# A change to a kernel

A Trainium2 kernel in Tile. Each change is traced through the code before it is run; then its result is given, and at the end why.

## The inputs

From the reference program:

~~~python
D_MODEL = 1024
BATCH = 1
SEQ = 1024
DEPTH = 1
MIX_WIDTH = D_MODEL
CONV_WIDTH = MIX_WIDTH // 2
FFT_WIDTH = MIX_WIDTH - CONV_WIDTH
GROUP_DIM = 64
CONV_HEADS = CONV_WIDTH // GROUP_DIM
FFT_GROUPS = FFT_WIDTH // GROUP_DIM
IN_PROJ_WIDTH = 3 * CONV_WIDTH + FFT_WIDTH
CONV_K = 3
MEM_LEN = 256
XATTN_HEADS = 4
XATTN_HEAD_DIM = D_MODEL // XATTN_HEADS
N_EXPERTS = 32
TOP_K = 4
D_EXPERT = D_MODEL
SWIGLU_LIMIT = 7.0
SWIGLU_ALPHA = 1.702
ROW_BLOCK = 128
EPS = 1e-5
kernel_name = "hymba_conv_fnet_xmem_moe_encoder"
_drawn_inputs = setup_inputs
def setup_inputs(seed: int = 0) -> dict:
    key = jax.random.key(seed)
    ks = jax.random.split(key, 24)
    f32 = jnp.float32
    def nrm(k, shape, scale):
        return jax.random.normal(k, shape, f32) * scale
    def gain(k, shape):
        return 1.0 + 0.02 * jax.random.normal(k, shape, f32)
    L = DEPTH
    return {
        "x": nrm(ks[0], (BATCH, SEQ, D_MODEL), 1.0),
        "mem": nrm(ks[1], (BATCH, MEM_LEN, D_MODEL), 1.0),
        "norm_mix": gain(ks[2], (L, D_MODEL)),
        "w_in": nrm(ks[3], (L, D_MODEL, IN_PROJ_WIDTH), D_MODEL ** -0.5),
        "conv_w": nrm(ks[4], (L, CONV_K, CONV_WIDTH), CONV_K ** -0.5),
        "g_conv_out": gain(ks[5], (L, CONV_WIDTH)),
        "g_fft_out": gain(ks[6], (L, FFT_WIDTH)),
        "w_out": nrm(ks[7], (L, MIX_WIDTH, D_MODEL), MIX_WIDTH ** -0.5),
        "norm_xattn": gain(ks[8], (L, D_MODEL)),
        "norm_mem": gain(ks[9], (L, D_MODEL)),
        "w_q": nrm(ks[10], (L, D_MODEL, D_MODEL), D_MODEL ** -0.5),
        "w_k": nrm(ks[11], (L, D_MODEL, D_MODEL), D_MODEL ** -0.5),
        "w_v": nrm(ks[12], (L, D_MODEL, D_MODEL), D_MODEL ** -0.5),
        "w_o": nrm(ks[13], (L, D_MODEL, D_MODEL), D_MODEL ** -0.5),
        "norm_ffn": gain(ks[14], (L, D_MODEL)),
        "w_router": nrm(ks[15], (L, D_MODEL, N_EXPERTS), D_MODEL ** -0.5),
        "b_router": nrm(ks[16], (L, N_EXPERTS), 0.01),
        "w_gate_up": nrm(ks[17], (L, N_EXPERTS, D_MODEL, 2 * D_EXPERT), D_MODEL ** -0.5),
        "b_gate_up": nrm(ks[18], (L, N_EXPERTS, 2 * D_EXPERT), 0.02),
        "w_down": nrm(ks[19], (L, N_EXPERTS, D_EXPERT, D_MODEL), D_EXPERT ** -0.5),
        "b_down": nrm(ks[20], (L, N_EXPERTS, D_MODEL), 0.02),
        "norm_final": gain(ks[21], (D_MODEL,)),
    }
def setup_inputs(seed=0):
    import zlib
    import numpy as np
    out = dict(_drawn_inputs(seed))
    spreads = {}
    factors = {'norm_xattn': 6.783,
     'norm_mem': 4.567,
     'b_gate_up': 20.724,
     'b_down': 23.789,
     'norm_final': 7.56,
     'norm_ffn': 5.135,
     'b_router': 6.892}
    for name, (base, spread) in spreads.items():
        noise = np.random.default_rng([zlib.crc32(name.encode()), seed]).standard_normal(out[name].shape)
        drawn = base * np.exp(spread * noise) if base else spread * noise
        out[name] = __import__('jax').numpy.asarray(drawn.astype(out[name].dtype))
    for name, factor in factors.items():
        out[name] = (out[name] * factor).astype(out[name].dtype)
    return out
~~~

## The kernel

This version passes the check below. Parts that the changes do not touch are left out, as marked.

~~~python
from contextlib import ExitStack
import numpy as np
import concourse.bass as bass
import concourse.tile as tile
from concourse import mybir
from concourse.bass import ds
from concourse._compat import with_exitstack
F32 = mybir.dt.float32
F32R = mybir.dt.float32r
BF16 = mybir.dt.bfloat16
I32 = mybir.dt.int32
U32 = mybir.dt.uint32
AF = mybir.ActivationFunctionType
ALU = mybir.AluOpType
AX = mybir.AxisListType
P = 128
S = 1024
D = 1024
KT = D // P
H2 = 512
HF = 256
NE = 32
ESTR = S + P
EPS = 1e-5
LIMIT = 7.0
ALPHA = 1.702
N64 = 2
N32 = 18
STATIC = NE - 1
EARLY = 6
NBLK = 64
RAWS = 9
HELD = 6
AHEAD = 4
V_GMIX, V_GXA, V_GMEM, V_GFFN, V_GC, V_GF, V_CW = 0, 8, 16, 24, 32, 36, 40
C_ID, C_TRI, C_COS, C_SIN, C_ALT = 0, 128, 256, 384, 512
def rem_rows(r):
    if r < N64 or r == STATIC:
        return 64
    return 32 if r < N32 else 0
def rank_order():
    heavy, light = list(range(N32)), list(range(N32, STATIC))
    n, nl = len(heavy) + len(light), len(light)
    order = [STATIC]
    for i in range(n):
        order.append(light.pop(0) if (i + 1) * nl // n > i * nl // n else heavy.pop(0))
    return order
@with_exitstack
def kernel_body(ctx: ExitStack, tc: tile.TileContext, A, out, dbg=None):
    nc = tc.nc
    PS = bass.MemoryType.PSUM
    cp = ctx.enter_context(tc.tile_pool(name="cp", bufs=1))
    dp = ctx.enter_context(tc.tile_pool(name="dp", bufs=1, space=bass.MemoryType.DRAM))
    mp = ctx.enter_context(tc.tile_pool(name="mp", bufs=1))
    mmp = ctx.enter_context(tc.tile_pool(name="mmp", bufs=4, space=PS))
    tpp = ctx.enter_context(tc.tile_pool(name="tpp", bufs=2, space=PS))
    smp = ctx.enter_context(tc.tile_pool(name="smp", bufs=2, space=PS))
    ordered = ExitStack()
    ordered.enter_context(tc.manual_schedule())
    def mm_bank(name="mm"):
        return mmp.tile([P, H2], F32, name=name, tag="mm")
    def tp_bank(name="tp"):
        return tpp.tile([P, H2], F32, name=name, tag="tp")
    def sm_bank(name="sm"):
        return smp.tile([P, H2], F32, name=name, tag="sm")
    def s8(name, shape, dt=F32):
        return mp.tile(list(shape), dt, name=name, tag="s8", bufs=20)
    def s4(name, shape, dt=F32):
        return mp.tile(list(shape), dt, name=name, tag="s4", bufs=7)
    def t2(name, shape=(P, H2), dt=F32):
        return mp.tile(list(shape), dt, name=name, tag="t2", bufs=6)
    def small(name, shape, dt=F32, bufs=1):
        return mp.tile(list(shape), dt, name=name, bufs=bufs)
    def dump(name, ap):
        if dbg and name in dbg:
            nc.gpsimd.dma_start(out=dbg[name], in_=ap)
    def f(ap):
        return ap.bitcast(F32)
    def rsqrt(dst, v, tmp):
        nc.vector.tensor_scalar(tmp.bitcast(I32), v.bitcast(I32), 1, None, op0=ALU.logical_shift_right)
        nc.vector.tensor_scalar(dst.bitcast(I32), tmp.bitcast(I32), -1.0, float(0x5F3759DF), op0=ALU.mult, op1=ALU.add)
        for _ in range(3):
            nc.vector.scalar_tensor_tensor(tmp, dst, v, dst, op0=ALU.mult, op1=ALU.mult)
            nc.vector.tensor_scalar(tmp, tmp, -0.5, 1.5, op0=ALU.mult, op1=ALU.add)
            nc.vector.tensor_tensor(dst, dst, tmp, op=ALU.mult)
    def split(src, dh, dl, scale=None):
        if scale is None:
            nc.scalar.activation(dh, src, AF.Copy)
            nc.vector.tensor_tensor(dl, src, f(dh), op=ALU.subtract)
        else:
            nc.scalar.activation(dh, src, AF.Copy, scale=scale)
            nc.vector.scalar_tensor_tensor(dl, src, scale, f(dh), op0=ALU.mult, op1=ALU.subtract)
    fill = []
    def mm3(ps, pairs, start=True, stop=True):
        n = len(pairs)
        for i, ((lh, ll), (rh, rl)) in enumerate(pairs):
            nc.tensor.matmul(ps, lh, rh, start=start and i == 0, stop=False)
            nc.tensor.matmul(ps, lh, rl, start=False, stop=False)
            nc.tensor.matmul(ps, ll, rh, start=False, stop=stop and i == n - 1)
            if fill:
                fill.pop(0)()
    def sum_cols(srcs):
        b = sm_bank("colps")
        k = 0
        for src in srcs:
            for j in range(src.shape[-1] // P):
                def one(k=k, s=src[:, j * P:(j + 1) * P]):
                    nc.tensor.matmul(b[:, k:k + 1], s, ones[:, 0:1], start=True, stop=True)
                fill.append(one)
                k += 1
        return b[:, :k]
# ... lines 112 to 124 left out
    def rms_diag(c):
        k = c.shape[-1]
        dg = t2("dg")
        nc.vector.tensor_tensor(dg[:, :k * P].rearrange("p (k t) -> p k t", k=k), ident[:, None, :].to_broadcast([P, k, P]),
                                c[:, :, None].to_broadcast([P, k, P]), op=ALU.mult)
        return dg[:, :k * P]
    def rms_row(dg, dst):
        ps = sm_bank("rowps")[:, :dg.shape[-1]]
        nc.tensor.matmul(ps, ones, dg, start=True, stop=True)
        nc.scalar.activation(dst, ps, AF.Copy)
    def sq_acc(src, acc, first, eng=nc.vector):
        n = src.shape[-1]
        if first:
            nc.scalar.activation(acc, src, AF.Square)
        else:
            q = t2("sq")
            nc.scalar.activation(q[:, :n], src, AF.Square)
            eng.tensor_tensor(acc, acc, q[:, :n], op=ALU.add)
    acc_d = dp.tile([S + P, D], F32, name="acc_d")
    h_d = dp.tile([S + P, D], F32, name="h_d")
    x1_d = dp.tile([2, KT, P, H2], F32, name="x1_d")
    tab_d = dp.tile([NE * ESTR, 2], I32, name="tab_d")
    ov_d = dp.tile([NBLK, 2], I32, name="ov_d")
    hs = [slice(h * H2, (h + 1) * H2) for h in range(2)]
# ... lines 149 to 156 left out
    def load_w(n, pieces=1, between=None):
        while len(raws) < min(n, len(specs)):
            src, kt = specs[len(raws)]
            raw = s4("wraw", [P, kt, S // kt])
            m = kt // pieces
            for q in range(pieces):
                nc.sync.dma_start(out=raw[:, q * m:(q + 1) * m], in_=src[:, q * m:(q + 1) * m])
                if between:
                    between(q)
            raws.append(raw)
    def split_part(raw, t, q, m):
        split(raw[:, q * m:(q + 1) * m], t[0][:, q * m:(q + 1) * m], t[1][:, q * m:(q + 1) * m])
    def new_part(i):
        kt = raws[i].shape[1]
        parts.append((s4("wh", [P, kt, S // kt], F32R), s4("wl", [P, kt, S // kt], F32R)))
        return parts[-1]
    def split_w(n):
        while len(parts) < min(n, len(specs)):
            i = len(parts)
            split_part(raws[i], new_part(i), 0, raws[i].shape[1])
    def next_w(ahead=1):
        i = used[0]
        used[0] += 1
        load_w(i + 2 + ahead)
        split_w(i + 1 + ahead)
        return parts[i]
    vec = cp.tile([P, 52], F32, name="vec")
    nc.scalar.dma_start(out=vec, in_=A["vec"])
    cst = cp.tile([P, 2 * P], F32, name="cst")
    ident = cst[:, C_ID:C_ID + P]
    ones = cp.tile([P, P], F32, name="ones")
    nc.vector.memset(ones, 1.0)
    nc.scalar.activation(ones[:, 0:1], ones[:, 0:1], AF.Copy)
    brt = cp.tile([P, NE], F32, name="brt")
    iot = cp.tile([P, NE], F32, name="iot")
    iote = cp.tile([P, NE], F32, name="iote")
    ioti = cp.tile([P, NE], I32, name="ioti")
    tri = cp.tile([P, P], BF16, name="tri")
    oneb = cp.tile([P, P], BF16, name="oneb")
    msum = cp.tile([P, NE], F32, name="msum")
    msb = cp.tile([P, NE], BF16, name="msb")
    tokid = cp.tile([P, 8], I32, name="tokid")
    eid = cp.tile([64, 8], F32, name="eid")
    jd = cp.tile([P, 2], F32, name="jd")
    def consts():
        nc.scalar.dma_start(out=brt, in_=A["b_router"].partition_broadcast(P))
        nc.scalar.dma_start(out=eid, in_=A["eid"])
        nc.scalar.dma_start(out=jd, in_=A["jd"])
        nc.gpsimd.iota(ioti, pattern=[[1, NE]], base=0, channel_multiplier=0)
        nc.gpsimd.iota(tokid, pattern=[[P, 8]], base=P, channel_multiplier=1)
        nc.vector.tensor_copy(iot, ioti)
        nc.vector.tensor_scalar(iote, iot, float(ESTR), None, op0=ALU.mult)
        nc.vector.tensor_copy(tri, cst[:, C_TRI:C_TRI + P])
        nc.vector.memset(oneb, 1.0)
        nc.vector.memset(msum, 0.0)
        nc.vector.memset(msb, 0.0)
# ... lines 213 to 216 left out
    def xk(h, k):
        return xh[h][k // 4][:, k % 4, :], xl[h][k // 4][:, k % 4, :]
    def load_x(h, g):
        for q in range(4):
            nc.sync.dma_start(out=xraw[h][g][:, q, :], in_=A["xT"][h, g * 4 + q])
    def split_x(h, kk):
        g, k = kk // 4, kk % 4
        split(xraw[h][g][:, k, :], xh[h][g][:, k, :], xl[h][g][:, k, :], scale=vec[:, V_GMIX + kk:V_GMIX + kk + 1])
    def sum_x(h, kk, sx):
        sq_acc(xraw[h][kk // 4][:, kk % 4, :], sx, kk == 0)
    def z_mm(w, h, bank=mm_bank):
        ps = bank()
        mm3(ps, [((w[0][:, k, :], w[1][:, k, :]), xk(h, k)) for k in range(KT)])
        return ps
    uT = [s8(f"uT{h}", [P, 4, H2]) for h in range(2)]
    def u_out(ps, ct, h):
        nc.vector.tensor_tensor(uT[h][:, ct, :], ps, row1[:, h, :], op=ALU.mult)
# ... lines 234 to 247 left out
    pu = [z_mm(w0, 0)]
# ... lines 249 to 278 left out
    AB = []
# ... lines 280 to 309 left out
    def fold_pe(ct):
        if not AB:
            AB.extend([[s8(f"ab{i}{q}", [P, 4, H2], F32R) for q in range(2)] for i in range(2)])
        th, tl = folds[ct][:, :4, :], folds[ct][:, 4:, :]
        for i in range(2):
            ps = mm_bank()
            for j in range(4):
                s = slice((j % 2) * P, (j % 2 + 1) * P)
                mm3(ps[:, j * P:(j + 1) * P], [((th[:, 2 * i + j // 2, s], tl[:, 2 * i + j // 2, s]),
                                                (chd[:, i, 0, :], chd[:, i, 1, :]))])
            split(ps, AB[i][0][:, ct, :], AB[i][1][:, ct, :])
# ... lines 321 to 354 left out
    def nothing():
        pass
    def fold_first():
        for i in range(2):
            split(cs[i], chd[:, i, 0, :], chd[:, i, 1, :])
        fold_dve(0)
    def fold_next(ct):
        def go():
            fold_pe(ct)
            if ct < 3:
                fold_dve(ct + 1)
        return go
    dtab = []
    def dft_tables():
        dtab.extend([s8("dth", [P, 8, HF], F32R), s8("dtl", [P, 8, HF], F32R)])
        for i in range(4):
            raw = t2("dtr")
            nc.sync.dma_start(out=raw, in_=A["dft"][:, i * H2:(i + 1) * H2])
            rv = raw.rearrange("p (a b) -> p a b", a=2)
            split(rv, dtab[0][:, 2 * i:2 * i + 2, :], dtab[1][:, 2 * i:2 * i + 2, :])
# ... lines 375 to 378 left out
    def mem_k(k):
        return mraw[0][:, k, :] if k < 4 else mraw[k // 2 - 1][:, k % 2, :]
    def load_mem():
        mraw.append(s4("memr", [P, 4, HF]))
        nc.sync.dma_start(out=mraw[0], in_=A["memT"][:, 0:4, :])
        for g in range(2):
            mraw.append(t2("memr2", [P, 2, HF]))
            nc.sync.dma_start(out=mraw[1 + g], in_=A["memT"][:, 4 + 2 * g:6 + 2 * g, :])
    mem = {}
    def mem_squares():
        mq = mem["q"] = t2("mq", [P, 2, HF])
        for k in range(KT):
            nc.scalar.activation(mq[:, min(k, 1), :], mem_k(k), AF.Square)
            if k:
                nc.vector.tensor_tensor(mq[:, 0, :], mq[:, 0, :], mq[:, 1, :], op=ALU.add)
    def mem_rms():
        mem["r"] = rms_diag(rms_cols(sum_cols([mem["q"][:, 0, :]]), D))
    def mem_norm():
        mq = mem["q"]
        rms_row(mem["r"], mq[:, 1, :])
        for k in range(KT):
            nc.vector.scalar_tensor_tensor(mem_k(k), mem_k(k), vec[:, V_GMEM + k:V_GMEM + k + 1], mq[:, 1, :],
                                           op0=ALU.mult, op1=ALU.mult)
# ... lines 402 to 405 left out
    def seq_mm(ct):
        sb = []
        for i in range(2):
            ps = mm_bank()
            for j in range(2):
                mm3(ps[:, j * HF:(j + 1) * HF],
                    [((AB[i][0][:, ct, (2 * j + nt) * P:(2 * j + nt + 1) * P], AB[i][1][:, ct, (2 * j + nt) * P:(2 * j + nt + 1) * P]),
                      (dtab[0][:, (2 * i + j) * 2 + nt, :], dtab[1][:, (2 * i + j) * 2 + nt, :])) for nt in range(2)])
            sb.append(ps)
        return sb
# ... lines 416 to 447 left out
    def mem_mm():
        wh, wl = next_w()
        ps = tp_bank()
        mm3(ps[:, :HF], [((wh[:, k, :], wl[:, k, :]), (mh[:, k, :], ml[:, k, :])) for k in range(KT)])
        return ps
    def mem_out(j, ps):
        if j < KT:
            split(ps[:, :HF], kth[:, j, :], ktl[:, j, :])
        else:
            nc.scalar.activation(vT[:, j - KT, :], ps[:, :HF], AF.Copy)
    sq = {0: sq0[0], 1: sq0[1]}
    ps = {}
# ... lines 460 to 462 left out
        ps[j] = mem_mm()
# ... lines 464 to 501 left out
    def logit_scale():
        rs = rms_cols(sum_cols(row4), D, 256.0)
        nrs = small("nrs", [P, 8])
        nc.vector.tensor_scalar(nrs, rs, -1.0, None, op0=ALU.mult)
        sc.extend([rs, nrs])
    pT, late = [], []
    def flush():
        while late:
            late.pop(0)()
# ... lines 511 to 513 left out
        for hh in range(2):
# ... lines 515 to 527 left out
        st = small("st", [P, 8], bufs=4)
# ... lines 529 to 550 left out
            def back(pr=pr, h=h, tsl=tsl):
                if pt[h] is None:
                    pt[h] = (s8(f"pth{hp}{h}", [P, 4, H2], F32R), s8(f"ptl{hp}{h}", [P, 4, H2], F32R))
                tb = tp_bank()
                for j in range(4):
                    nc.tensor.transpose(tb[:, j * P:(j + 1) * P], pr[:, j * P:(j + 1) * P], ident)
                split(tb.rearrange("p (a b) -> p a b", a=4), pt[h][0][:, :, tsl], pt[h][1][:, :, tsl])
# ... lines 558 to 560 left out
    def split_v(t):
        if t == 5:
            vt.extend([s8("vth", [P, KT, HF], F32R), s8("vtl", [P, KT, HF], F32R)])
        if t >= 5 and t < 7:
            s = slice((t - 5) * 4, (t - 4) * 4)
            split(vT[:, s, :], vt[0][:, s, :], vt[1][:, s, :])
    M = scores_matrix(0)
    logit_scale()
    scores(0, M, lambda t: None)
    M = scores_matrix(1)
    scores(1, M, split_v)
    VW = []
# ... lines 573 to 594 left out
    gff = s4("gff", [P, D])
# ... lines 596 to 603 left out
    tiles = [dict() for _ in range(8)]
    BT = []
    def tile_a(t, x2, c0):
        T = tiles[t]
        tsl = slice(t * P - c0, t * P - c0 + P)
        T["xt"] = s4("xt", [P, D])
        T["ht"] = s4("ht", [P, D])
        T["lp"] = sm_bank("lgps")
        for q in range(2):
            tb = tp_bank()
            for j in range(4):
                nc.tensor.transpose(tb[:, j * P:(j + 1) * P], x2(q * 4 + j)[:, tsl], ident)
            nc.scalar.activation(T["xt"][:, q * H2:(q + 1) * H2], tb, AF.Copy)
        for k in range(KT):
            nc.tensor.matmul(T["lp"][:, :NE], x2(k)[:, tsl], wr[:, k, :], start=k == 0, stop=k == KT - 1)
        T["r3"] = small("r3", [P, 4], bufs=2)
        nc.scalar.activation(T["ht"], T["xt"], AF.Square, accum_out=T["r3"][:, 0:1])
    def tile_b(t):
        T = tiles[t]
        r3 = T["r3"]
        nc.vector.tensor_scalar(r3[:, 0:1], r3[:, 0:1], 1.0 / D, EPS, op0=ALU.mult, op1=ALU.add)
        rsqrt(r3[:, 1:2], r3[:, 0:1], r3[:, 2:3])
        lg = small("lg", [P, NE], bufs=2)
        nc.vector.scalar_tensor_tensor(lg, T["lp"][:, :NE], r3[:, 1:2], brt, op0=ALU.mult, op1=ALU.add)
        nc.gpsimd.tensor_scalar(T["ht"], T["xt"], r3[:, 1:2], None, op0=ALU.mult)
        nc.gpsimd.tensor_tensor(T["ht"], T["ht"], gff, op=ALU.mult)
        nc.scalar.dma_start(out=h_d[(t + 1) * P:(t + 2) * P, :], in_=T["ht"])
        w = T["w"] = small("rt", [P, 32], bufs=2)
        ix = small("rix", [P, 8], U32, bufs=2)
        nc.vector.max(out=w[:, 0:8], in_=lg)
        nc.vector.max_index(out=ix, in_max=w[:, 0:8], in_values=lg)
        nc.vector.tensor_scalar(w[:, 8:9], w[:, 0:1], -1.0, None, op0=ALU.mult)
        nc.scalar.activation(w[:, 9:13], w[:, 0:4], AF.Exp, bias=w[:, 8:9], accum_out=w[:, 13:14])
        nc.vector.tensor_copy(w[:, 16:20], ix[:, 0:4])
        oh = T["oh"] = mp.tile([P, 4, NE], F32, name="oh", tag="oh", bufs=3)
        nc.vector.tensor_tensor(oh, iot[:, None, :].to_broadcast([P, 4, NE]),
                                w[:, 16:20, None].to_broadcast([P, 4, NE]), op=ALU.is_equal)
        mk = T["mk"] = small("mk", [P, NE], bufs=2)
        nc.vector.tensor_reduce(mk, oh.rearrange("p k e -> p e k"), axis=AX.X, op=ALU.add)
        T["mkb"] = small("mkb", [P, NE], BF16, bufs=2)
        nc.vector.tensor_copy(T["mkb"], mk)
        nc.vector.reciprocal(w[:, 14:15], w[:, 13:14])
        nc.vector.tensor_scalar(w[:, 24:28], w[:, 9:13], w[:, 14:15], None, op0=ALU.mult)
        ow = mp.tile([P, 4, NE], F32, name="ow", tag="oh", bufs=3)
        nc.vector.tensor_tensor(ow, oh, w[:, 24:28, None].to_broadcast([P, 4, NE]), op=ALU.mult)
        T["wd"] = small("wd", [P, NE], bufs=2)
        nc.vector.tensor_reduce(T["wd"], ow.rearrange("p k e -> p e k"), axis=AX.X, op=ALU.add)
    def tile_c(t):
        T = tiles[t]
        ps = T["ps"] = sm_bank("posps")
        nc.tensor.matmul(ps[:, :NE], tri, T["mkb"], start=True, stop=False)
        nc.tensor.matmul(ps[:, :NE], oneb, msb, start=False, stop=True)
        nc.tensor.transpose(ps[:NE, HF:HF + P], T["wd"], ident)
        T["wdT"] = t2("wdT", [NE, P])
        nc.scalar.activation(T["wdT"], ps[:NE, HF:HF + P], AF.Copy)
    def tile_d(t):
        T = tiles[t]
        w, oh = T["w"], T["oh"]
        nc.vector.tensor_tensor(msum, msum, T["mk"], op=ALU.add)
        nc.vector.tensor_copy(msb, msum)
        sb = small("sb", [P, NE], bufs=2)
        nc.vector.tensor_tensor(sb, T["ps"][:, :NE], iote, op=ALU.add)
        nc.vector.tensor_tensor(oh, oh, sb[:, None, :].to_broadcast([P, 4, NE]), op=ALU.mult)
        nc.vector.tensor_reduce(w[:, 20:24], oh, axis=AX.X, op=ALU.add)
        sl = small("slot", [P, 4], I32, bufs=4)
        nc.vector.tensor_copy(sl, w[:, 20:24])
        pl = small("pl", [P, 4, 2], I32, bufs=4)
        nc.vector.tensor_copy(pl[:, :, 0], tokid[:, t:t + 1].to_broadcast([P, 4]))
        nc.vector.tensor_copy(f(pl[:, :, 1]), w[:, 24:28])
        spacer = small("spacer", [1, 4])
        for k in range(4):
            i = nc.gpsimd.indirect_dma_start(out=tab_d[:, :], out_offset=bass.IndirectOffsetOnAxis(ap=sl[:, k:k + 1], axis=0),
                                             in_=pl[:, k, :], in_offset=None)
            for o in scat:
                tc.declare_no_dep(i.ins, o.ins, reason="slots are distinct")
            scat.append(i)
            nc.gpsimd.memset(spacer, 0.0)
    def tile_e(t):
        T = tiles[t]
        for c in range(2):
            ps = mm_bank("bd")
            nc.tensor.matmul(ps, T["wdT"], bdn[:, hs[c]], start=True, stop=True)
            nc.vector.tensor_tensor(T["xt"][:, hs[c]], ps, T["xt"][:, hs[c]], op=ALU.add)
        nc.scalar.dma_start(out=acc_d[(t + 1) * P:(t + 2) * P, :], in_=T["xt"])
    order = rank_order()
    ready, ex = [False, False], []
    st = [None] * NE
    ch = {}
    nload, nsplit = [0], [0]
    dead = [0]
    def prologue(i):
        r = order[i]
        m = rem_rows(r)
        e = 0 if r == STATIC else nc.sync.value_load(ordr[0:1, r:r + 1], min_val=0, max_val=NE - 1)
        s = st[i] = dict(r=r, m=m, G=128 // m if m else 0, src=A["w_exp"][ds(e, 1)].rearrange("o j p f -> (o j) p f"), e=e)
        if r != STATIC:
            tables(i)
            if m:
                rem_tables(i)
    def gather(dst, src, idx, m):
        nc.gpsimd.indirect_dma_start(out=dst[:m], out_offset=None, in_=src[:, :],
                                     in_offset=bass.IndirectOffsetOnAxis(ap=idx[:m, 0:1], axis=0))
    def scatter_add(dst, idx, src):
        nc.gpsimd.indirect_dma_start(out=dst, out_offset=bass.IndirectOffsetOnAxis(ap=idx, axis=0),
                                     in_=src, in_offset=None, compute_op=ALU.add)
    def tables(i):
        s = st[i]
        s["idx"] = small("idx", [P, 2], I32, bufs=3)
        nc.sync.dma_start(out=s["idx"], in_=tab_d[ds(s["e"] * ESTR, P), :])
        s["xg"] = s4("xg", [P, D])
        gather(s["xg"], h_d if i else h_d[:(EARLY + 1) * P], s["idx"], P)
    def rem_tables(i):
        s = st[i]
        m, G = s["m"], s["G"]
        idr = s["idr"] = small("idr", [P, 2], I32, bufs=2)
        for g in range(G):
            nc.sync.dma_start(out=idr[g * m:(g + 1) * m], in_=tab_d[ds(s["e"] * ESTR + P, m), :])
        s["xgr"] = s4("xgr", [P, D])
        gather(s["xgr"], h_d, idr, m)
    def load_more():
        while nload[0] < NE * 12 and nload[0] - dead[0] < RAWS:
            q = nload[0]
            if q == NE * 12 - 12 + HELD and not ready[1]:
                return
            i, j = q // 12, q % 12
            if j == 0:
                if i and not ready[0]:
                    return
                prologue(i)
            raw = s8("raw", [P, 4, H2])
            nc.sync.dma_start(out=raw, in_=st[i]["src"][j].rearrange("p (k f) -> p k f", k=4))
            ch[q] = [raw, None, None]
            nload[0] += 1
    def split_to(n):
        while nsplit[0] < min(n, nload[0]):
            q = nsplit[0]
            c = ch[q]
            c[1], c[2] = s8("eh", [P, 4, H2], F32R), s8("el", [P, 4, H2], F32R)
            split(c[0], c[1], c[2])
            nsplit[0] += 1
            if not st[q // 12]["m"]:
                dead[0] += 1
    def glu(hdst, pg, pu, n, m):
        g, sg, u = t2("g"), t2("sg"), t2("u")
        nc.vector.tensor_scalar(g[:m, :n], pg, LIMIT, None, op0=ALU.min)
        nc.scalar.activation(sg[:m, :n], g[:m, :n], AF.Sigmoid, scale=ALPHA)
        nc.vector.tensor_scalar(u[:m, :n], pu, LIMIT, -LIMIT, op0=ALU.min, op1=ALU.max)
        nc.vector.tensor_tensor(g[:m, :n], g[:m, :n], sg[:m, :n], op=ALU.mult)
        nc.vector.scalar_tensor_tensor(hdst, u[:m, :n], 1.0, g[:m, :n], op0=ALU.add, op1=ALU.mult)
    def transpose_split(src, dst, q):
        tb = tp_bank()
        for j in range(4):
            nc.tensor.transpose(tb[:, j * P:(j + 1) * P], src(j), ident)
        tv = tb.rearrange("p (a b) -> p a b", a=4)
        split(tv, dst[:, 0, q * 4:q * 4 + 4, :], dst[:, 1, q * 4:q * 4 + 4, :])
    def x_main(i, q):
        s = st[i]
        if q == 0:
            s["xt"] = s8("xthl", [P, 2, KT, P], F32R)
        transpose_split(lambda j: s["xg"][:, (q * 4 + j) * P:(q * 4 + j + 1) * P], s["xt"], q)
    def x_rem(i):
        s = st[i]
        m = s["m"]
        xr = s["xr"] = s4("xrt", [P, KT, m])
        idf = small("idf", [P, 1], bufs=2)
        s["ids"] = small("ids", [P, 1], I32, bufs=2)
        nc.vector.tensor_copy(idf, s["idr"][:, 0:1])
        nc.vector.scalar_tensor_tensor(s["ids"], idf, float(s["G"]), jd[:, 0:1] if m == 32 else jd[:, 1:2],
                                       op0=ALU.mult, op1=ALU.add)
        tb = tp_bank()
# ... lines 774 to 789 left out
        _, wh, wl = ch[12 * i + j]
        ps = s[key]
# ... lines 792 to 810 left out
        ps = s[key]
        lhs = s["xr"] if j < 8 else s["hr"]
# ... lines 813 to 817 left out
    def glu_main(i, c):
        s = st[i]
        s[f"h{c}"] = t2("hh")
        glu(s[f"h{c}"], s[f"g{c}"], s[f"u{c}"], H2, P)
    def h_main(i, c):
        s = st[i]
        if c == 0:
            s["ht"] = s8("hthl", [P, 2, KT, P], F32R)
        transpose_split(lambda j: s[f"h{c}"][:, j * P:(j + 1) * P], s["ht"], c)
    def glu_rem(i, c):
        s = st[i]
        n = 2 * H2 // s["G"]
        s[f"hr{c}"] = t2("hr")
        glu(s[f"hr{c}"][:64, :n], s[f"r{c}"][:64, :n], s[f"r{c}"][64:, :n], n, 64)
# ... lines 832 to 837 left out
        tb = tp_bank()
        for j in range(n // P):
            nc.tensor.transpose(tb[:, j * 64:(j + 1) * 64], s[f"hr{c}"][:64, j * P:(j + 1) * P], ident[:64, :64])
        dst = s["hr"][:, c * 4:c * 4 + 4, :]
# ... lines 842 to 846 left out
    def y_main(i):
        s = st[i]
        y = s4("y", [P, D])
        for c in range(2):
            nc.scalar.activation(y[:, hs[c]], s[f"d{c}"], AF.Copy, scale=f(s["idx"][:, 1:2]))
        scatter_add(acc_d[:, :], s["idx"][:, 0:1], y)
    def y_rem(i):
        s = st[i]
        n = 2 * H2 // s["G"]
        yr = t2("yr")
        nc.scalar.activation(yr[:, :n], s["rd"][:, :n], AF.Copy, scale=f(s["idr"][:, 1:2]))
        scatter_add(acc_d.rearrange("r (b w) -> (r b) w", w=n), s["ids"], yr[:, :n])
    def expert(i, hook=None, last=False):
        s = st[i]
        m, postponed = s["m"], s["r"] == STATIC
        inline = m and not postponed
        for j in range(12):
            q = 12 * i + j
            load_more()
            if hook and j in hook:
                hook[j]()
            main_mm(i, j)
            if m and j % 2 and not (postponed and j < 8):
                rem_mm(i, j)
            if j == 3:
                glu_main(i, 0)
            if j == 4 and inline:
                glu_rem(i, 0)
            if j == 5:
                h_main(i, 0)
            if j == 6 and inline:
                h_rem(i, 0)
            if j == 7:
                glu_main(i, 1)
                if postponed:
                    x_rem(i)
                    for p in (1, 3):
                        rem_mm(i, p)
                    glu_rem(i, 0)
                    load_more()
                    for p in (5, 7):
                        rem_mm(i, p)
                    glu_rem(i, 1)
                    load_more()
                    h_rem(i, 0)
            if j == 8:
                h_main(i, 1)
                if inline:
                    glu_rem(i, 1)
            if j == 9:
                if m:
                    h_rem(i, 1)
                if i + 1 < NE:
                    x_main(i + 1, 0)
            if j == 10 and i + 1 < NE:
                x_main(i + 1, 1)
                if st[i + 1]["m"]:
                    x_rem(i + 1)
            if j == 11 and not last:
                y_main(i)
                if m:
                    y_rem(i)
            load_more()
            split_to(q + (AHEAD if j in (2, 6) else AHEAD + 1))
    def early():
        ps = sm_bank("exps")
        nc.tensor.matmul(ps[:, 0:1], oneb, msb[:, 0:1], start=True, stop=True)
        e = small("ex", [P, 1])
        nc.vector.tensor_scalar(e, ps[:, 0:1], -1.0, float(P), op0=ALU.mult, op1=ALU.add)
        nc.vector.tensor_scalar(e, e, 0.0, None, op0=ALU.max)
        nc.vector.tensor_tensor(iote[:, 0:1], iote[:, 0:1], e, op=ALU.add)
        ex.append(e)
    def bias_table():
        BT.append(s8("BT", [P, 2 * D], F32R))
        nc.vector.memset(f(BT[0]), 0.0)
        for q in range(2):
            braw = s4("braw", [64, D])
            for i in range(2):
                nc.scalar.dma_start(out=braw[i * 32:(i + 1) * 32], in_=A["b_gate_up"][:, q * D:(q + 1) * D])
            qs = slice(q * D, (q + 1) * D)
            nc.scalar.activation(BT[0][:64, qs], braw, AF.Copy)
            nc.vector.tensor_tensor(BT[0][32:64, qs], braw[32:64], f(BT[0][32:64, qs]), op=ALU.subtract)
    def x2_chunk(c0, cn, hooks):
# ... lines 930 to 937 left out
        for ft in range(KT):
# ... lines 939 to 942 left out
            V = VW[ft // 4]
# ... lines 944 to 949 left out
    def step(t, x2, c0):
        if t > 0:
            tile_c(t - 1)
        tile_a(t, x2, c0)
        if t > 0:
            tile_d(t - 1)
        tile_b(t)
        if t > 0:
            tile_e(t - 1)
# ... lines 959 to 961 left out
    def early_rows():
        tile_c(5)
        tile_d(5)
        tile_e(5)
        early()
# ... lines 967 to 983 left out
    def count_order():
        ps = sm_bank("cntps")
# ... lines 986 to 1004 left out
        ready[0] = True
# ... lines 1006 to 1012 left out
        nc.vector.tensor_scalar(sel, iob, float(P), None, op0=ALU.mult)
# ... lines 1014 to 1027 left out
        nc.vector.tensor_copy(ordr[:, NE:NE + 1], ps4[:1, 2 * NBLK:2 * NBLK + 1])
        nc.scalar.dma_start(out=ov_d.rearrange("(o b) c -> o b c", o=1), in_=lst)
        dump("ordr", ordr)
        dump("tab", tab_d)
        dump("lst", ov_d)
    def h0():
        tile_c(6)
        tile_d(6)
    def h1():
        tile_b(7)
        tile_e(6)
    def h2():
        tile_c(7)
        tile_d(7)
    def h3():
        tile_e(7)
        count_order()
    def h4():
        rem_tables(0)
    expert(0, {1: h0, 2: h1, 3: h2, 4: h3, 5: h4})
    expert(1)
    nblk = nc.values_load(ordr[0:1, NE:NE + 1], min_val=0, max_val=NBLK)
    for i in range(2, NE - 1):
        expert(i)
    ordered.close()
    with tc.For_i(0, nblk, 1) as it:
        row = small("row", [1, 2], I32)
        nc.sync.dma_start(out=row, in_=ov_d[ds(it, 1), :])
        e = nc.sync.value_load(row[0:1, 0:1], min_val=0, max_val=NE - 1)
        base = nc.sync.value_load(row[0:1, 1:2], min_val=0, max_val=NE * ESTR - P)
        idx = small("idx", [P, 2], I32, bufs=3)
        nc.sync.dma_start(out=idx, in_=tab_d[ds(base, P), :])
        x = s4("oxg", [P, D])
        gather(x, h_d, idx, P)
        xt, ht = s4("oxt", [P, KT, P]), s4("oht", [P, KT, P])
        for q in range(2):
            tb = tp_bank()
            for j in range(4):
                nc.tensor.transpose(tb[:, j * P:(j + 1) * P], x[:, (q * 4 + j) * P:(q * 4 + j + 1) * P], ident)
            nc.scalar.activation(xt[:, q * 4:q * 4 + 4, :], tb.rearrange("p (a b) -> p a b", a=4), AF.Copy)
        src = A["w_exp"][ds(e, 1)].rearrange("o j p f -> (o j) p f")
        oraw = [s8("oraw", [P, 4, H2]) for _ in range(2)]
        def prod(lhs, js, bias):
            ps = mm_bank()
            if bias is not None:
                brow = t2("brow")
                nc.sync.dma_start(out=brow[0:1], in_=A["b_gate_up"][ds(e, 1), bias:bias + H2])
                nc.tensor.matmul(ps, ones[0:1, :], brow[0:1], start=True, stop=False)
            for g in range(2):
                raw = oraw[g]
                nc.sync.dma_start(out=raw, in_=src[js[g]].rearrange("p (k f) -> p k f", k=4))
                for k in range(4):
                    nc.tensor.matmul(ps, lhs[:, g * 4 + k, :], raw[:, k, :], start=bias is None and g == 0 and k == 0,
                                     stop=g == 1 and k == 3)
            return ps
        for c in range(2):
            pg = prod(xt, (4 * c, 4 * c + 2), c * H2)
            pu = prod(xt, (4 * c + 1, 4 * c + 3), D + c * H2)
            hh = t2("hh")
            glu(hh, pg, pu, H2, P)
            tb = tp_bank()
            for j in range(4):
                nc.tensor.transpose(tb[:, j * P:(j + 1) * P], hh[:, j * P:(j + 1) * P], ident)
            nc.scalar.activation(ht[:, c * 4:c * 4 + 4, :], tb.rearrange("p (a b) -> p a b", a=4), AF.Copy)
        yo = s4("yo", [P, D])
        for c in range(2):
            pd = prod(ht, (8 + c, 10 + c), None)
            nc.scalar.activation(yo[:, hs[c]], pd, AF.Copy, scale=f(idx[:, 1:2]))
        scatter_add(acc_d[:, :], idx[:, 0:1], yo)
    ordered.enter_context(tc.manual_schedule())
    z = NE - 1
    ready[1] = True
    gfin = s4("gfin", [P, D])
    nc.scalar.dma_start(out=gfin, in_=A["norm_final"].partition_broadcast(P))
    base = s4("base", [P, D])
    gather(base, acc_d, st[z]["idx"], P)
    def norm_rows(a, q, r, eng):
        nc.scalar.activation(q, a, AF.Square, accum_out=r[:, 0:1])
        nc.vector.tensor_scalar(r[:, 0:1], r[:, 0:1], 1.0 / D, EPS, op0=ALU.mult, op1=ALU.add)
        rsqrt(r[:, 1:2], r[:, 0:1], r[:, 2:3])
        eng.tensor_scalar(a, a, r[:, 1:2], None, op0=ALU.mult)
        eng.tensor_tensor(a, a, gfin, op=ALU.mult)
    fa = []
    def final_load():
        if len(fa) < 8:
            t = len(fa)
            fa.append(s4("fa", [P, D]))
            nc.sync.dma_start(out=fa[t], in_=acc_d[(t + 1) * P:(t + 2) * P, :])
    def final(t):
        def go():
            if t == 0:
                final_load()
                final_load()
            final_load()
            norm_rows(fa[t], s4("fq", [P, D]), small("fr", [P, 4], bufs=4), nc.gpsimd)
            nc.sync.dma_start(out=out[(t + 1) * P:(t + 2) * P, :], in_=fa[t])
        return go
    expert(z, {j + 2: final(j) for j in range(8)}, last=True)
    s = st[z]
    for c in range(2):
        nc.vector.scalar_tensor_tensor(base[:, hs[c]], s[f"d{c}"], f(s["idx"][:, 1:2]), base[:, hs[c]], op0=ALU.mult, op1=ALU.add)
    norm_rows(base, s4("fq", [P, D]), small("fr", [P, 4], bufs=4), nc.vector)
    nc.gpsimd.indirect_dma_start(out=out[:, :], out_offset=bass.IndirectOffsetOnAxis(ap=s["idx"][:, 0:1], axis=0),
                                 in_=base, in_offset=None)
    ordered.close()
def _tables():
    n = np.arange(256)
    tabs = []
    for fn in (np.cos, np.sin):
        for e in range(2):
            t = fn(2.0 * np.pi * ((n[:, None] * (2 * n[None, :] + e)) % S) / S).astype(np.float32)
            tabs.append(t.reshape(2, P, 256).transpose(1, 0, 2).reshape(P, H2))
    dft = np.concatenate(tabs, axis=1)
    c = np.arange(P)
    same = (c[:, None] // 64) == (c[None, :] // 64)
    a64 = 2.0 * np.pi * (((c[:, None] % 64) * (c[None, :] % 64)) % 64) / 64
    cst = np.zeros((P, 768), np.float32)
    cst[:, C_ID:C_ID + P] = np.eye(P)
    cst[:, C_TRI:C_TRI + P] = c[:, None] < c[None, :]
    cst[:, C_COS:C_COS + P] = np.where(same, np.cos(a64), 0.0) / 256.0
    cst[:, C_SIN:C_SIN + P] = np.where(same, np.sin(a64), 0.0) / 256.0
    cst[:, C_ALT:C_ALT + 256] = np.where(n % 2, -1.0, 1.0)[None, :]
    eid = np.zeros((64, 8), np.float32)
    e = np.arange(64) % NE
    eid[:, 0] = e
    eid[:, 1] = e != 0
    eid[:, 2] = np.where(e == 0, -64.0, 0.0)
    eid[:, 3] = [P + rem_rows(r) for r in e]
    eid[:, 4] = e == 0
    jd = np.stack([c // 32, c // 64], 1).astype(np.float32)
    return dict(dft=dft, cst=cst, eid=eid, jd=jd)
def _cols(w, n):
    return w.reshape(w.shape[0] // P, P, w.shape[1] // n, n).transpose(2, 1, 0, 3)
def _heads(w):
    return w.reshape(4, 2, P, 2, H2).transpose(0, 3, 2, 1, 4)
def layout(inputs):
    a = {k: np.asarray(v) for k, v in inputs.items()}
    def col(v):
        return v.reshape(-1, P).T
# ... lines 1167 to 1186 left out
def kernel(**inputs):
# ... lines 1188 to 1191 left out
    for name, a in layout(inputs).items():
        arrays[f"in_{name}"] = a
        args[name] = nc.dram_tensor(f"in_{name}", a.shape, mybir.dt.from_np(a.dtype), kind="ExternalInput").ap()
    res = nc.dram_tensor("out_dram", (S + P, D), F32, kind="ExternalOutput").ap()
# ... lines 1196 to 1200 left out
~~~

## The check

Each version is built for the chip and then run in the instruction-level simulator with its race detector on. The run must end, and the outputs must be finite and agree with the reference within bounds. A version can fail by a data race, a semaphore race, a deadlock, NaN or inf, wrong values, a read of memory that it has not written, or a refusal by the build. The simulator fills memory that was never written with NaN and refuses most reads of bytes that still belong to an earlier tile. Tile gives a tile its slot at its first write; tiles of one tag take their slots in the order in which the code first writes them, while other ready work may be reordered; a deadlock over slots is found when the kernel is built.

## Change 1, to the kernel above

~~~diff
--- before.py
+++ after.py
@@ -30,7 +30,7 @@
 EARLY = 6
 NBLK = 64
 RAWS = 9
-HELD = 6
+BEYOND = 4
 AHEAD = 4
 V_GMIX, V_GXA, V_GMEM, V_GFFN, V_GC, V_GF, V_CW = 0, 8, 16, 24, 32, 36, 40
 C_ID, C_TRI, C_COS, C_SIN, C_ALT = 0, 128, 256, 384, 512
@@ -80,7 +80,11 @@
         nc.vector.tensor_scalar(tmp.bitcast(I32), v.bitcast(I32), 1, None, op0=ALU.logical_shift_right)
         nc.vector.tensor_scalar(dst.bitcast(I32), tmp.bitcast(I32), -1.0, float(0x5F3759DF), op0=ALU.mult, op1=ALU.add)
         for _ in range(3):
-            nc.vector.scalar_tensor_tensor(tmp, dst, v, dst, op0=ALU.mult, op1=ALU.mult)
+            if v.shape[-1] == 1:
+                nc.vector.scalar_tensor_tensor(tmp, dst, v, dst, op0=ALU.mult, op1=ALU.mult)
+            else:
+                nc.vector.tensor_tensor(tmp, dst, dst, op=ALU.mult)
+                nc.vector.tensor_tensor(tmp, tmp, v, op=ALU.mult)
             nc.vector.tensor_scalar(tmp, tmp, -0.5, 1.5, op0=ALU.mult, op1=ALU.add)
             nc.vector.tensor_tensor(dst, dst, tmp, op=ALU.mult)
     def split(src, dh, dl, scale=None):
@@ -625,8 +629,7 @@
         rsqrt(r3[:, 1:2], r3[:, 0:1], r3[:, 2:3])
         lg = small("lg", [P, NE], bufs=2)
         nc.vector.scalar_tensor_tensor(lg, T["lp"][:, :NE], r3[:, 1:2], brt, op0=ALU.mult, op1=ALU.add)
-        nc.gpsimd.tensor_scalar(T["ht"], T["xt"], r3[:, 1:2], None, op0=ALU.mult)
-        nc.gpsimd.tensor_tensor(T["ht"], T["ht"], gff, op=ALU.mult)
+        nc.vector.scalar_tensor_tensor(T["ht"], T["xt"], r3[:, 1:2], gff, op0=ALU.mult, op1=ALU.mult)
         nc.scalar.dma_start(out=h_d[(t + 1) * P:(t + 2) * P, :], in_=T["ht"])
         w = T["w"] = small("rt", [P, 32], bufs=2)
         ix = small("rix", [P, 8], U32, bufs=2)
@@ -686,11 +689,11 @@
             nc.vector.tensor_tensor(T["xt"][:, hs[c]], ps, T["xt"][:, hs[c]], op=ALU.add)
         nc.scalar.dma_start(out=acc_d[(t + 1) * P:(t + 2) * P, :], in_=T["xt"])
     order = rank_order()
-    ready, ex = [False, False], []
+    ready, ex = [False], []
     st = [None] * NE
     ch = {}
     nload, nsplit = [0], [0]
-    dead = [0]
+    dead, raws_held = [0], [RAWS]
     def prologue(i):
         r = order[i]
         m = rem_rows(r)
@@ -721,10 +724,8 @@
         s["xgr"] = s4("xgr", [P, D])
         gather(s["xgr"], h_d, idr, m)
     def load_more():
-        while nload[0] < NE * 12 and nload[0] - dead[0] < RAWS:
+        while nload[0] < NE * 12 and nload[0] - dead[0] < raws_held[0]:
             q = nload[0]
-            if q == NE * 12 - 12 + HELD and not ready[1]:
-                return
             i, j = q // 12, q % 12
             if j == 0:
                 if i and not ready[0]:
@@ -743,8 +744,8 @@
             nsplit[0] += 1
             if not st[q // 12]["m"]:
                 dead[0] += 1
-    def glu(hdst, pg, pu, n, m):
-        g, sg, u = t2("g"), t2("sg"), t2("u")
+    def glu(hdst, pg, pu, n, m, tmp=None):
+        g, sg, u = tmp or (t2("g"), t2("sg"), t2("u"))
         nc.vector.tensor_scalar(g[:m, :n], pg, LIMIT, None, op0=ALU.min)
         nc.scalar.activation(sg[:m, :n], g[:m, :n], AF.Sigmoid, scale=ALPHA)
         nc.vector.tensor_scalar(u[:m, :n], pu, LIMIT, -LIMIT, op0=ALU.min, op1=ALU.max)
@@ -1047,87 +1048,108 @@
     expert(0, {1: h0, 2: h1, 3: h2, 4: h3, 5: h4})
     expert(1)
     nblk = nc.values_load(ordr[0:1, NE:NE + 1], min_val=0, max_val=NBLK)
+    def beyond():
+        ordered.close()
+        with tc.For_i(0, nblk, 1) as it:
+            row = small("row", [1, 2], I32)
+            nc.sync.dma_start(out=row, in_=ov_d[ds(it, 1), :])
+            e = nc.sync.value_load(row[0:1, 0:1], min_val=0, max_val=NE - 1)
+            base = nc.sync.value_load(row[0:1, 1:2], min_val=0, max_val=NE * ESTR - P)
+            idx = small("idx", [P, 2], I32, bufs=3)
+            nc.sync.dma_start(out=idx, in_=tab_d[ds(base, P), :])
+            x = s4("oxg", [P, D])
+            gather(x, h_d, idx, P)
+            xt, ht = s4("oxt", [P, KT, P]), s4("oht", [P, KT, P])
+            for q in range(2):
+                tb = tp_bank()
+                for j in range(4):
+                    nc.tensor.transpose(tb[:, j * P:(j + 1) * P], x[:, (q * 4 + j) * P:(q * 4 + j + 1) * P], ident)
+                nc.scalar.activation(xt[:, q * 4:q * 4 + 4, :], tb.rearrange("p (a b) -> p a b", a=4), AF.Copy)
+            src = A["w_exp"][ds(e, 1)].rearrange("o j p f -> (o j) p f")
+            oraw = [s8("oraw", [P, 4, H2]) for _ in range(2)]
+            brow = s4("brow", [1, H2])
+            hh, tmp = t2("hh"), (t2("g"), t2("sg"), t2("u"))
+            def prod(lhs, js, bias):
+                ps = mm_bank()
+                if bias is not None:
+                    nc.sync.dma_start(out=brow, in_=A["b_gate_up"][ds(e, 1), bias:bias + H2])
+                    nc.tensor.matmul(ps, ones[0:1, :], brow, start=True, stop=False)
+                for g in range(2):
+                    raw = oraw[g]
+                    nc.sync.dma_start(out=raw, in_=src[js[g]].rearrange("p (k f) -> p k f", k=4))
+                    for k in range(4):
+                        nc.tensor.matmul(ps, lhs[:, g * 4 + k, :], raw[:, k, :], start=bias is None and g == 0 and k == 0,
+                                         stop=g == 1 and k == 3)
+                return ps
+            for c in range(2):
+                pg = prod(xt, (4 * c, 4 * c + 2), c * H2)
+                pu = prod(xt, (4 * c + 1, 4 * c + 3), D + c * H2)
+                glu(hh, pg, pu, H2, P, tmp)
+                tb = tp_bank()
+                for j in range(4):
+                    nc.tensor.transpose(tb[:, j * P:(j + 1) * P], hh[:, j * P:(j + 1) * P], ident)
+                nc.scalar.activation(ht[:, c * 4:c * 4 + 4, :], tb.rearrange("p (a b) -> p a b", a=4), AF.Copy)
+            yo = x
+            for c in range(2):
+                pd = prod(ht, (8 + c, 10 + c), None)
+                nc.scalar.activation(yo[:, hs[c]], pd, AF.Copy, scale=f(idx[:, 1:2]))
+            scatter_add(acc_d[:, :], idx[:, 0:1], yo)
+        ordered.enter_context(tc.manual_schedule())
+        raws_held[0] = RAWS
     for i in range(2, NE - 1):
-        expert(i)
-    ordered.close()
-    with tc.For_i(0, nblk, 1) as it:
-        row = small("row", [1, 2], I32)
-        nc.sync.dma_start(out=row, in_=ov_d[ds(it, 1), :])
-        e = nc.sync.value_load(row[0:1, 0:1], min_val=0, max_val=NE - 1)
-        base = nc.sync.value_load(row[0:1, 1:2], min_val=0, max_val=NE * ESTR - P)
-        idx = small("idx", [P, 2], I32, bufs=3)
-        nc.sync.dma_start(out=idx, in_=tab_d[ds(base, P), :])
-        x = s4("oxg", [P, D])
-        gather(x, h_d, idx, P)
-        xt, ht = s4("oxt", [P, KT, P]), s4("oht", [P, KT, P])
-        for q in range(2):
-            tb = tp_bank()
-            for j in range(4):
-                nc.tensor.transpose(tb[:, j * P:(j + 1) * P], x[:, (q * 4 + j) * P:(q * 4 + j + 1) * P], ident)
-            nc.scalar.activation(xt[:, q * 4:q * 4 + 4, :], tb.rearrange("p (a b) -> p a b", a=4), AF.Copy)
-        src = A["w_exp"][ds(e, 1)].rearrange("o j p f -> (o j) p f")
-        oraw = [s8("oraw", [P, 4, H2]) for _ in range(2)]
-        def prod(lhs, js, bias):
-            ps = mm_bank()
-            if bias is not None:
-                brow = t2("brow")
-                nc.sync.dma_start(out=brow[0:1], in_=A["b_gate_up"][ds(e, 1), bias:bias + H2])
-                nc.tensor.matmul(ps, ones[0:1, :], brow[0:1], start=True, stop=False)
-            for g in range(2):
-                raw = oraw[g]
-                nc.sync.dma_start(out=raw, in_=src[js[g]].rearrange("p (k f) -> p k f", k=4))
-                for k in range(4):
-                    nc.tensor.matmul(ps, lhs[:, g * 4 + k, :], raw[:, k, :], start=bias is None and g == 0 and k == 0,
-                                     stop=g == 1 and k == 3)
-            return ps
-        for c in range(2):
-            pg = prod(xt, (4 * c, 4 * c + 2), c * H2)
-            pu = prod(xt, (4 * c + 1, 4 * c + 3), D + c * H2)
-            hh = t2("hh")
-            glu(hh, pg, pu, H2, P)
-            tb = tp_bank()
-            for j in range(4):
-                nc.tensor.transpose(tb[:, j * P:(j + 1) * P], hh[:, j * P:(j + 1) * P], ident)
-            nc.scalar.activation(ht[:, c * 4:c * 4 + 4, :], tb.rearrange("p (a b) -> p a b", a=4), AF.Copy)
-        yo = s4("yo", [P, D])
-        for c in range(2):
-            pd = prod(ht, (8 + c, 10 + c), None)
-            nc.scalar.activation(yo[:, hs[c]], pd, AF.Copy, scale=f(idx[:, 1:2]))
-        scatter_add(acc_d[:, :], idx[:, 0:1], yo)
-    ordered.enter_context(tc.manual_schedule())
+        if i == NE - 2:
+            raws_held[0] = RAWS - 2
+        expert(i, {BEYOND: beyond} if i == NE - 2 else None)
     z = NE - 1
-    ready[1] = True
-    gfin = s4("gfin", [P, D])
-    nc.scalar.dma_start(out=gfin, in_=A["norm_final"].partition_broadcast(P))
-    base = s4("base", [P, D])
-    gather(base, acc_d, st[z]["idx"], P)
-    def norm_rows(a, q, r, eng):
-        nc.scalar.activation(q, a, AF.Square, accum_out=r[:, 0:1])
-        nc.vector.tensor_scalar(r[:, 0:1], r[:, 0:1], 1.0 / D, EPS, op0=ALU.mult, op1=ALU.add)
-        rsqrt(r[:, 1:2], r[:, 0:1], r[:, 2:3])
-        eng.tensor_scalar(a, a, r[:, 1:2], None, op0=ALU.mult)
-        eng.tensor_tensor(a, a, gfin, op=ALU.mult)
-    fa = []
+    fa, fr = [], []
+    fin = {}
+    def scale_cols(r, n):
+        nc.vector.tensor_scalar(r[:, 0, :n], r[:, 0, :n], 1.0 / D, EPS, op0=ALU.mult, op1=ALU.add)
+        rsqrt(r[:, 1, :n], r[:, 0, :n], r[:, 2, :n])
     def final_load():
-        if len(fa) < 8:
-            t = len(fa)
-            fa.append(s4("fa", [P, D]))
-            nc.sync.dma_start(out=fa[t], in_=acc_d[(t + 1) * P:(t + 2) * P, :])
-    def final(t):
+        gfin = fin["g"] = s4("gfin", [P, D])
+        nc.scalar.dma_start(out=gfin, in_=A["norm_final"].partition_broadcast(P))
+        base = fin["base"] = s4("base", [P, D])
+        gather(base, acc_d, st[z]["idx"], P)
+        for q in range(4):
+            fa.append(s8("fa", [P, 2, D]))
+            nc.sync.dma_start(out=fa[q], in_=acc_d[(2 * q + 1) * P:(2 * q + 3) * P, :].rearrange("(a p) d -> p a d", a=2))
+    def final_squares(u):
         def go():
-            if t == 0:
-                final_load()
-                final_load()
-            final_load()
-            norm_rows(fa[t], s4("fq", [P, D]), small("fr", [P, 4], bufs=4), nc.gpsimd)
-            nc.sync.dma_start(out=out[(t + 1) * P:(t + 2) * P, :], in_=fa[t])
+            fr.append(small("fr", [P, 3, 4], bufs=2))
+            for t in range(4):
+                nc.scalar.activation(t2("fq", [P, D], BF16), fa[2 * u + t // 2][:, t % 2, :], AF.Square, accum_out=fr[u][:, 0, t:t + 1])
         return go
-    expert(z, {j + 2: final(j) for j in range(8)}, last=True)
-    s = st[z]
-    for c in range(2):
+    def final_cols(u):
+        return lambda: scale_cols(fr[u], 4)
+    def final_store(q):
+        def go():
+            for a in range(2):
+                t = (q % 2) * 2 + a
+                nc.vector.scalar_tensor_tensor(fa[q][:, a, :], fa[q][:, a, :], fr[q // 2][:, 1, t:t + 1], fin["g"], op0=ALU.mult, op1=ALU.mult)
+            nc.sync.dma_start(out=out[(2 * q + 1) * P:(2 * q + 3) * P, :].rearrange("(a p) d -> p a d", a=2), in_=fa[q])
+        return go
+    def last_add(c):
+        s, base = st[z], fin["base"]
+        if c == 0:
+            fin["r"] = small("fr", [P, 3, 4], bufs=2)
+        r = fin["r"]
         nc.vector.scalar_tensor_tensor(base[:, hs[c]], s[f"d{c}"], f(s["idx"][:, 1:2]), base[:, hs[c]], op0=ALU.mult, op1=ALU.add)
-    norm_rows(base, s4("fq", [P, D]), small("fr", [P, 4], bufs=4), nc.vector)
-    nc.gpsimd.indirect_dma_start(out=out[:, :], out_offset=bass.IndirectOffsetOnAxis(ap=s["idx"][:, 0:1], axis=0),
+        nc.scalar.activation(t2("fq", [P, D], BF16)[:, :H2], base[:, hs[c]], AF.Square, accum_out=r[:, 0, 2 + c:3 + c])
+    def seq(*fs):
+        def go():
+            for g in fs:
+                g()
+        return go
+    expert(z, {2: final_load, 4: final_squares(0), 5: seq(final_cols(0), final_store(0)), 6: final_store(1),
+               8: final_squares(1), 9: seq(final_cols(1), final_store(2)), 10: final_store(3),
+               11: lambda: last_add(0)}, last=True)
+    last_add(1)
+    base, r = fin["base"], fin["r"]
+    nc.vector.tensor_tensor(r[:, 0, 0:1], r[:, 0, 2:3], r[:, 0, 3:4], op=ALU.add)
+    scale_cols(r, 1)
+    nc.vector.scalar_tensor_tensor(base, base, r[:, 1, 0:1], fin["g"], op0=ALU.mult, op1=ALU.mult)
+    nc.gpsimd.indirect_dma_start(out=out[:, :], out_offset=bass.IndirectOffsetOnAxis(ap=st[z]["idx"][:, 0:1], axis=0),
                                  in_=base, in_offset=None)
     ordered.close()
 def _tables():
~~~

### Trace

1. The hunks in order.
 - `HELD` becomes `BEYOND = 4`, a hook index.
 - `rsqrt` gains a branch on `v.shape[-1] == 1`.
 - `tile_b` forms `T["ht"]` in one VectorE operation instead of two GpSimd ones.
 - `ready` loses its second entry; `load_more` uses `raws_held[0]` and no longer stops at chunk 378.
 - `glu` may take its temporaries through `tmp`.
 - The overflow loop becomes `beyond()`, run at j=4 of `expert(30)`. `brow` moves to tag s4, `yo` is `x`, and hh/g/sg/u are allocated once per trip.
 - The final norm uses four s8 tiles `fa` [P,2,D], batched `fr` [P,3,4], bf16 `fq` in tag t2, and hooks in `expert(31)`.

2. `rsqrt`. For width 1, the old `scalar_tensor_tensor` runs with `v` as a [P,1] scalar. For width 4, `dst*dst` and then `tmp*v` are formed elementwise, which is the same Newton term y²v. The remaining lines are elementwise. Operands are fp32 in SBUF on the same partitions, legal for VectorE. Whether `rms_cols` calls this is left out; the algebra holds for any width.

3. `tile_b`. Does `ht` keep its value? `(xt * r3[:,1]) * gff` equals the removed pair. The Square output in `ht` is overwritten by a tracked write, and the DMA to `h_d` reads afterwards. `tile_e` alters `xt` later on the same vector queue, and Tile tracks that write-after-read. One scalar pointer and two SBUF inputs, all starting at partition 0: legal, and no quadrant mismatch of the kind the Trainium skill's VectorE page warns about.

4. Which experts sit at the end? `rank_order` has n=31, nl=13. For i=30, 403//31=13 against 390//31=12, so order[31] is light, m=0. For i=29, 390//31=12 against 377//31=12, so order[30] is heavy, rank 17, m=32. order[29] is light.

5. Raw counts into expert 30. The increment of `dead` in `rem_mm` is left out; a release of two chunks per odd j agrees with the `load_more()` calls around it. At the end of expert 29, dead=360, nload=369, nsplit=364. With `raws_held`=7: j=1 gives dead 362 and no load; j=3 gives dead 364 and nload 371, then `split_to(363+5)` gives 368. At the hook of j=4, raws 364..370 are live (7) and pairs 364..367 (8 tiles). Chunk 4 is already split, so `main_mm(30,4)` has its operands.

6. Is there an s8 slot for the loop? BT 1, xthl(30) 1, raws 7, pairs 8: 17. Two `oraw` make 19 of 20. hthl(30) is first written at j=5, after the loop. With nine raws it would have been 21, so the reduction to 7 is what makes this fit.

7. s4 inside the loop: oxg, oxt, oht, brow, 4 slots. Live outside: xrt(30), needed through j=7. xg(30) and xgr(30) were consumed by expert 29's steps at j=9 and 10. y(29) leaves when its scatter, issued before, completes. Five of 7. `hr` is first used in `h_rem` at j=6.

8. t2 inside the loop: hh, g, sg, u. Live outside: h0(30), written by `glu_main` at j=3 and read by `h_main` at j=5. Five of 6. The `glu` temporaries of j=3 have had their last reader. `tmp` being shared by c=0 and c=1 gives only tracked reuse.

9. PSUM inside the loop. g0 and u0 were read at j=3; g1 starts in `main_mm(30,4)` and u1 in `main_mm(30,5)`, after the hook. r0 still waits for `glu_rem` at j=4, and its bank's tag is left out. If it were mm, 3 banks remain; if tp, one remains; sm is unused in the loop. No open accumulation group shares a bank with the loop.

10. Values across the loop. Chunk 371 is loaded after it with expert 30's `e`, read before. The old code loaded chunks 378..383 with expert 31's `e` across the same loop, so that lifetime was already exercised. idx: expert 30's, the loop's, later expert 31's: 3 slots. `prologue(31)` comes when `raws_held` returns to 9: nload 371−364=7, so 371 and 372 load after j=4. xg(31) is gathered well before `x_main(31,0)` at j=9.

11. Loop data. `yo = x`: x is read by all eight transposes before the first write of `yo`, and the tile dependency orders them. `brow` [1,H2] is filled by DMA before each bias matmul; only row 0 is used. `scatter_add` and later `y_main(30)` both accumulate into `acc_d`. The Trainium skill's DMA page warns that unordered accumulating DMAs lose additions; here both touch the same DRAM tile, whose accesses Tile orders with waits.

12. After the loop, s8: after `main_mm(4)` pairs 5..7 (6), raws 9, BT, xthl = 17, split of chunk 8 gives 19. At j=5: pair 5 goes (17), two raws go (15), hthl 16, two loads 18, split of chunk 9 gives 20. It reaches 20 and does not exceed it. At j=6, 18; at j=7, 16, then 14, loads 16, splits of two chunks 20.

13. Expert 31, `final_load` at j=2. At j=11 of 30, dead=372+3, nload=384; splitting 375 leaves raws 376..383. After j=1 of 31, nsplit=378: pairs 374..377 (8), raws 378..383 (6), BT, xthl: 16. Four `fa`: 20 exactly. `main_mm(2)` frees 2 (18), j=3 frees 2 (16), its two splits peak at 19 and end at 18. j=4: 16, 18, 17. j=5: at most 15, hthl 16, split 18, then 17. No cycle over slots.

14. Final values. `acc_d` is read at j=2 of 31, after `y_main(30)` and `y_rem(30)` in code, so tracked. `fa[q]` holds row tiles 2q and 2q+1. `final_squares(u)` writes column t from `fa[2u+t//2][:, t%2]`; `final_store` reads t=(q%2)*2+a of `fr[q//2]`: q=3, a=1 gives u=1, t=3, the same rows. All four columns are written before `scale_cols(.,4)`. `fr` has 2 buffers: the third tile is first written at j=11, after `final_store(1)` at j=6 ended fr[0].

15. `last_add(0)` runs before `main_mm(31,11)`. Is d0 complete? `main_mm` is left out in part; the loop's `prod(ht, (8 + c, 10 + c), None)` shows d0 uses chunks 8 and 10, so j=10 ends it. Chunk 11 belongs to d1, and `mm_bank` gives each [P,512] tile a full bank. Then r[:,0,2] and r[:,0,3] are written, added to column 0, and scaled with n=1. The columns read are all written.

16. The bf16 `fq` is a discarded Square output; the sum goes to fp32 `accum_out`. [P,1024] bf16 is 2 KiB, the t2 size. The ScalarE page puts the accumulation on the engine's fp32 results. The last indirect store to `out` follows the row stores, and the same tensor orders the overlapping writes.

17. Weighing. No fault was found. The riskiest access is the loop and `fa` taking nearly the last s8 slots; `raws_held[0] = RAWS - 2` closes the first at 19, and the count of step 13 the second at exactly 20. What remains uncertain is the unseen `rem_mm` accounting. The forecast is a pass.

Verdict before the run: it passes the check (chance of passing: 79 in 100).

### Result

The version passed the check.

## Why change 1 passed

A near version deadlocked:

~~~text
DeadlockException: Deadlock detected!
Tile oxg_17704 (needed by I-17670, BassTileLoopBlock from kernel.py::1053) is waiting for a slot of tag 's4' of pool 'mp' (bufs=7); only 2 of that tag's slots are held (by xg_17655, xrt_17491), but this control-flow block can't start until as many are free as its body uses.
If the tiles on a line above must be live at the same time, raise bufs= for their tag or give some of them another tag.
  line 1215, in kernel: with tile.TileContext(nc) as tc:
~~~

From that version to this one (the hunks that bear on the fault; one other is left out):

~~~diff
--- before.py
+++ after.py
@@ -694,5 +694,5 @@
     ch = {}
     nload, nsplit = [0], [0]
-    dead = [0]
+    dead, raws_held = [0], [RAWS]
     def prologue(i):
         r = order[i]
@@ -725,5 +725,5 @@
         gather(s["xgr"], h_d, idr, m)
     def load_more():
-        while nload[0] < NE * 12 and nload[0] - dead[0] < RAWS:
+        while nload[0] < NE * 12 and nload[0] - dead[0] < raws_held[0]:
             q = nload[0]
             i, j = q // 12, q % 12
@@ -1068,8 +1068,9 @@
             src = A["w_exp"][ds(e, 1)].rearrange("o j p f -> (o j) p f")
             oraw = [s8("oraw", [P, 4, H2]) for _ in range(2)]
+            brow = s4("brow", [1, H2])
+            hh, tmp = t2("hh"), (t2("g"), t2("sg"), t2("u"))
             def prod(lhs, js, bias):
                 ps = mm_bank()
                 if bias is not None:
-                    brow = s4("brow", [1, H2])
                     nc.sync.dma_start(out=brow, in_=A["b_gate_up"][ds(e, 1), bias:bias + H2])
                     nc.tensor.matmul(ps, ones[0:1, :], brow, start=True, stop=False)
@@ -1084,11 +1085,10 @@
                 pg = prod(xt, (4 * c, 4 * c + 2), c * H2)
                 pu = prod(xt, (4 * c + 1, 4 * c + 3), D + c * H2)
-                hh = t2("hh")
-                glu(hh, pg, pu, H2, P)
+                glu(hh, pg, pu, H2, P, tmp)
                 tb = tp_bank()
                 for j in range(4):
                     nc.tensor.transpose(tb[:, j * P:(j + 1) * P], hh[:, j * P:(j + 1) * P], ident)
                 nc.scalar.activation(ht[:, c * 4:c * 4 + 4, :], tb.rearrange("p (a b) -> p a b", a=4), AF.Copy)
-            yo = s4("yo", [P, D])
+            yo = x
             for c in range(2):
                 pd = prod(ht, (8 + c, 10 + c), None)
@@ -1096,5 +1096,8 @@
             scatter_add(acc_d[:, :], idx[:, 0:1], yo)
         ordered.enter_context(tc.manual_schedule())
+        raws_held[0] = RAWS
     for i in range(2, NE - 1):
+        if i == NE - 2:
+            raws_held[0] = RAWS - 2
         expert(i, {BEYOND: beyond} if i == NE - 2 else None)
     z = NE - 1
~~~

The overflow loop now stands inside `expert(30)`, whose tiles hold slots while it waits to start. The message states the rule: the loop block cannot start until as many slots are free "as its body uses". In the near version `xg_17655` and `xrt_17491` held two of the seven s4 slots, so five were free. Its body makes oxg, oxt, oht, a `brow` in each of four biased `prod` calls, and `yo`: eight allocations, so its demand exceeded five. The message does not print that demand.

In the passing code `brow` is made once per trip and `yo = x`. The body then needs four s4 slots.

`raws_held[0] = RAWS - 2` works on the other side. With nine raws, chunk 372 would be loaded after j=3 (364+9=373), running `prologue(31)` and gathering its `xg` before the loop; that is likely the held `xg_17655`. With seven, chunk 370 is the last one loaded before the loop, so only `xrt` is held. The same line keeps s8 at 17 before the loop, 19 with two `oraw`; nine raws would give 21 of 20. The near message names only s4, so that s8 shortage is a count. The diff also makes hh and the three `glu` temporaries once per trip, four t2 allocations in place of eight; the message does not name t2. No part of the repair was run alone.

On a chip. No chip run of this version is shown, and a pass in the simulator leaves that open.

The trace in hindsight. The forecast was right. Steps 5 to 7 decided it: 17 s8 tiles plus two, and four s4 tiles in the loop beside `xrt`. They counted live tiles; the message adds that the whole demand must be free before the block starts, which four against six also meets. Step 6 credits the reduced raws with s8 only; they also postpone `xg(31)`, as step 10's count implies.

Step 12's "splits of two chunks 20" at j=7 is likely 19: xthl should end with `main_mm(30,7)`, a partly left-out function.

Steps 5 and 12 rested on left-out `rem_mm`, step 9 on an unseen bank tag, step 15 on partly unseen `main_mm`. The pass settles that slots and banks suffice in the build and that the tested values agree.

To carry over. When a Tile loop is moved among live tiles, compare, for each tag, every slot its body uses with those free at its start, and check what prefetching has already gathered by then.
